# A change to a kernel

A Trainium2 kernel in raw Bass. Each change is traced through the code before it is run; then its result is given, and at the end why.

## The inputs

From the reference program:

~~~python
D_MODEL = 1024
BATCH = 1
SEQ = 256
DEPTH = 2
PLE_DIM = 256
SC_WIDTH = 512
SC_CONV = 3
GLA_HEADS = 4
GLA_DK = 64
GLA_DV = 128
GLA_GATE_RANK = 16
GLA_TAU = 16.0
GLA_CHUNK = 64
MLA_HEADS = 4
MLA_NOPE = 128
MLA_ROPE = 64
MLA_V = 128
MLA_Q_RANK = 256
MLA_KV_RANK = 128
ROPE_THETA = 10000.0
Q_BLOCK = 128
N_GROUPS = 8
EXPERTS_PER_GROUP = 8
N_EXPERTS = N_GROUPS * EXPERTS_PER_GROUP
TOP_K = 2
EXPERT_HIDDEN = 256
MOE_BLOCK = 128
DN_ALPHA = (2 * DEPTH) ** 0.25
DN_BETA = (8 * DEPTH) ** -0.25
LN_EPS = 1e-5
RMS_EPS = 1e-6
GLA_QK = GLA_HEADS * GLA_DK
GLA_VW = GLA_HEADS * GLA_DV
MLA_QK = MLA_NOPE + MLA_ROPE
MLA_VW = MLA_HEADS * MLA_V
IN_SPLIT_SIZES = (SC_WIDTH, SC_WIDTH, SC_WIDTH,
                  GLA_QK, GLA_QK, GLA_VW, GLA_GATE_RANK, GLA_VW,
                  MLA_Q_RANK, MLA_KV_RANK, MLA_ROPE,
                  D_MODEL, D_MODEL, D_MODEL)
BR_WIDTH = SC_WIDTH + GLA_VW + MLA_VW
kernel_name = "hybrid_conv_gla_mla_hmoe_deepnorm"
~~~

The reference program's inputs, by name, type and shape:

~~~text
x: float32 [1, 256, 1024]
p: float32 [2, 1, 256, 256]
positions: int32 [1, 256]
ln0_g: float32 [1024]
ln0_b: float32 [1024]
w_in: float32 [2, 1024, 6608]
w_conv: float32 [2, 3, 512]
w_gla_gate: float32 [2, 16, 256]
b_gla_gate: float32 [2, 256]
gla_norm_g: float32 [2, 128]
mla_q_norm_g: float32 [2, 256]
mla_kv_norm_g: float32 [2, 128]
w_uq: float32 [2, 256, 768]
w_ukv: float32 [2, 128, 1024]
w_br: float32 [2, 1536, 1024]
w_o: float32 [2, 1024, 1024]
ln1_g: float32 [2, 1024]
ln1_b: float32 [2, 1024]
w_grp: float32 [2, 1024, 8]
b_grp: float32 [2, 8]
w_exp: float32 [2, 1024, 8, 8]
b_exp: float32 [2, 8, 8]
w_gate: float32 [2, 64, 1024, 256]
w_up: float32 [2, 64, 1024, 256]
w_down: float32 [2, 64, 256, 1024]
ln2_g: float32 [2, 1024]
ln2_b: float32 [2, 1024]
w_ple_gate: float32 [2, 1024, 1024]
b_ple_gate: float32 [2, 1024]
w_ple_up: float32 [2, 256, 1024]
ln3_g: float32 [2, 1024]
ln3_b: float32 [2, 1024]
~~~

## The kernel

This version passes the check below. Parts that the changes do not touch are left out, as marked.

~~~python
from contextlib import ExitStack
import numpy as np
import concourse.bass as bass
from concourse import mybir
F32 = mybir.dt.float32
I32 = mybir.dt.int32
U32 = mybir.dt.uint32
ALU = mybir.AluOpType
ACT = mybir.ActivationFunctionType
AX = mybir.AxisListType
D, SEQ, DEPTH, PLE = 1024, 256, 2, 256
T, K = SEQ // 128, D // 128
SC, GH, DK, DV, LR, CH = 512, 4, 64, 128, 16, 64
TAU = 16.0
MH, NOPE, ROPE, MV, QR, KVR = 4, 128, 64, 128, 256, 128
# ... lines 16 to 28 left out
RING = 12
SLOT = 2048
GROUPS = NE // 4
OVER = 16
ALLG = GROUPS + OVER // 4
ROUND = 2
JOBS = ["xT0_lo", "xT0_hi", "xT1_lo", "xT1_hi", "lat", "gr", "gqk", "vecT", "glr", "z", "latT", "krT", "gv", "qn",
        "qr", "kn", "vv", "ktT", "ab", "qrT", "AT", "sc0", "kv0", "kv2", "sc1", "ac", "ax", "pT0", "pT1", "glao",
        "yc"]
# ... lines 38 to 48 stand in the diff
assert len(JOBS) % 4 == 0
JOBS_OF = [len([j for j in JOBS[p::4] if j != "none"]) for p in range(4)]
# ... lines 51 to 58 stand in the diff
TAIL = ["p", "pup", "pgw0", "pgw1", "pgw2", "pgw3", "bple", "ln2", "ln3"]
TAIL0 = MOE0 + MOE_UNITS
PER_LAYER = TAIL0 + len(TAIL)
OVERG = OVER // 4
MID = GROUPS // 2
SIG, MERGED, EARLY, LATE, XSLOT = RING + 1, RING, RING + 2, RING + 8, RING + 9
SLOTS = RING + 10
def plan():
    order, last, landings, over_landings, layers = list(range(RING)), {}, {}, {}, []
# ... lines 68 to 75 stand in the diff
            slots += gate[s % 2] + up[s % 2] + down[s % 2]
        slots += [r[0], r[1], r[2], r[3], r[6], r[7], r[8], r[9], r[10]]
        prev, land, over = [], [], []
        for i in range(RING, SLOTS):
            last[i] = None
        for q, slot in enumerate(slots):
            prev.append(last.get(slot))
            last[slot] = 1 + L * PER_LAYER + q
            table = over_landings if MOE0 + 12 * MID <= q < MOE0 + 12 * (MID + OVERG) else landings
            table[slot] = table.get(slot, 0) + 1
            land.append(landings.get(slot, 0))
            over.append(over_landings.get(slot, 0))
# ... lines 88 to 91 left out
PLAN = plan()
SMALL_LOADS = 17
IDLE = {"first LayerNorm": 3, "first x": 1, "first xT": 1, "second tile": 1, "second x": 2, "router": 1, "first P": 1, "second LayerNorm": 6}
ROUND_LINKS, OVER_LINKS, TABLE_LINKS = 0, 0, 15
PAIRS = (MID - 2) // 2
def build(nc, a):
    ctx = ExitStack()
    with ctx:
        def sb(name, shape, dt=F32):
            return ctx.enter_context(nc.sbuf_tensor(name, shape, dt))
        def sem(name):
            return ctx.enter_context(nc.semaphore(name))
        ring = sb("ring", [128, RING, SLOT])
        x = sb("x", [128, T, D])
        xT = sb("xT", [128, K, SEQ])
        ident = sb("ident", [128, 128])
# ... lines 108 to 134 left out
        S = sb("scratch", [128, NS])
        used = [0]
        def area(n):
            o = used[0]
            used[0] += n
            assert used[0] <= NS, used[0]
            return o
        def v2(o, *dims):
            n = int(np.prod(dims))
            ap = S[:, o:o + n]
            if len(dims) == 1:
                return ap
            if len(dims) == 2:
                return ap.rearrange("p (a b) -> p a b", a=dims[0])
# ... lines 149 to 156 stand in the diff
        bcum = v2(oM + 2048, 2, SEQ)
        E3 = v2(oM + 2560, 2, SEQ)
        ktF = v2(oM + 3072, 2, SEQ)
        ke = v2(oM + 3584, 2, SEQ)
# ... lines 161 to 186 stand in the diff
        oQ = area(1024)
        qnT = v2(oQ, MH, SEQ)
        ycT = v2(oQ, MH, SEQ)
        oK = area(1024)
        knT = v2(oK, MH, SEQ)
        ybT = v2(oK, GH, SEQ)
        inv = v2(oK + 128, ROPE // 2)
        posf = v2(oK + 512, T)
        posi = v2(oK + 520, T).bitcast(I32)
# ... lines 196 to 201 stand in the diff
        Pw = [v2(area(256), T, 128) for _ in range(2)]
        NR = 4 * (ALLG + 1)
        rankx = v2(area(T * NR), T, NR)
        wx = v2(area(T * NR), T, NR)
        nov = v2(area(NE), NE)
        cum = v2(area(NE), NE)
        ov = v2(area(4 * OVER), 4, OVER)
        cnt = v2(area(NE), NE)
        assert used[0] <= slot0
        xgT = pads[:, 0:1024].rearrange("p (k n) -> p k n", k=K)
# ... lines 212 to 229 left out
        full = [sem(f"job_full{p}") for p in range(4)]
        free = [sem(f"job_free{p}") for p in range(4)]
        landed = [sem(f"landed{i}") for i in range(SLOTS)]
        over_landed = [sem(f"over_landed{i}") for i in range(SLOTS)]
        ring_free = sem("ring_free")
        x_ready = sem("x_ready")
        small = sem("small_loads")
        pre = [sem("first_x0"), sem("first_x1")]
        pre_pos, pre_vec = sem("first_positions"), sem("first_vec")
        x_begun = sem("x_begun")
        ln0_full, lnT_ready, xfinal = sem("ln0_full"), sem("lnT_ready"), sem("x_final")
        wgg_zero = sem("wgg_zero")
        inv_ready, pads_zero = sem("inv_ready"), sem("pads_zero")
        consts, ident_ready = sem("consts"), sem("ident_ready")
        dve_chain, act_chain = sem("dve_chain"), sem("act_chain")
        pool_chain = sem("pool_chain")
        ev = {n: sem(n) for n in (
            "lat_squares lat_normed kr_ready zabs_ready lnz_ready "
            "bcum_ready exps_ready gla_in_ready ktF_ready qr_ready "
            "ya_ready max0_ready exp0_ready "
# ... lines 250 to 255 stand in the diff
        h_full, silu_ready, h_ready = sem("h_full"), sem("silu_ready"), sem("h_ready")
        ht_full, ht_ready = sem("ht_full"), sem("ht_ready")
        y_full, y_ready, y_high = sem("y_full"), sem("y_ready"), sem("y_high")
        combined = sem("combined")
        out_done = sem("out_done")
        passed = sem("waits_passed")
        power_in, power_out = sem("power_in"), sem("power_out")
        eps_added, gained = sem("eps_added"), sem("gained")
        weights_ready = sem("weights_ready")
        def bank(p, i=0):
            return 2 * (p % 4) + i
        def job(name):
            n = JOBS.index(name)
            return n % 4, len([j for j in JOBS[n % 4:n:4] if j != "none"])
        def pair(name):
            p = job(name)[0]
            return ps[:, 2 * p:2 * p + 2, :].rearrange("p a b -> p (a b)")
        def half(name, i):
            return ps[:, 2 * job(name)[0] + i, :]
        def wait_full(eng, name, L):
            p, i = job(name)
            eng.wait_ge(full[p], L * JOBS_OF[p] + (i + 1))
# ... lines 278 to 280 left out
        def wait_read(eng, name, L):
            p, i = job(name)
            eng.wait_ge(free[p], L * JOBS_OF[p] + (i + 2))
        def unit_pos(name):
            return UNITS.index(name) if name in UNITS else TAIL0 + TAIL.index(name)
# ... lines 286 to 292 left out
        def unit(name, L):
            return slot_ap(PLAN[L]["slots"][unit_pos(name)])
        def wait_unit(eng, name, L):
            q = unit_pos(name)
            eng.wait_ge(landed[PLAN[L]["slots"][q]], 16 * PLAN[L]["land"][q])
# ... lines 298 to 302 left out
        def once(eng, name, L):
            eng.wait_ge(ev[name], L + 1)
        def alone(eng):
            eng.sem_inc(passed, 1)
# ... lines 307 to 309 left out
            def link(self, ins):
                self.c += 1
                ins.then_inc(self.s, 1)
                self.eng.wait_ge(self.s, self.base + self.c)
        def xT_turn(L, rnd, t):
            return 6 * L + 2 * rnd + t + 1
        def power(L, what, t=0):
# ... lines 317 to 320 left out
        def _(sp):
            def issue(q, L, src, dst):
                wait_slot(q, L)
                sp.dma_start(dst, src).then_inc(landed[PLAN[L]["slots"][q]], 16)
            def wait_slot(q, L):
                slot, prev = PLAN[L]["slots"][q], PLAN[L]["prev"][q]
                if prev is not None:
                    sp.wait_ge(ring_free, prev + 1)
                elif slot == XSLOT:
# ... lines 330 to 340 stand in the diff
            def rows_unit(q, L, w, r0, nk, c0, nc_):
                dst = slot_ap(PLAN[L]["slots"][q])[:, 0:nk * nc_].rearrange("p (k n) -> p k n", k=nk)
                issue(q, L, w_rows(w, L, r0, nk, c0, nc_), dst)
            def small_loads(L):
                sp.wait_ge(x_ready, 6 * L + 1)
                sp.dma_start(wlr[:, :, :], a["w_in"][L:L + 1, :, C_LR:C_LR + LR]
# ... lines 347 to 365 left out
            for L in range(DEPTH):
                for q, name in enumerate(UNITS):
                    if q == 4:
                        if L == 0:
                            sp.dma_start(slot_ap(PLAN[0]["carried"]), a["ln0"].rearrange("g d -> (g d)").unsqueeze(0)
                                         .to_broadcast([128, 2 * D])).then_inc(landed[PLAN[0]["carried"]], 16)
# ... lines 372 to 390 left out
                def load(q, n, experts, arrived, step=None, skipped=0):
                    slot, w = PLAN[L]["slots"][q + n], (a["w_gate"], a["w_up"], a["w_down"])[n // 4]
                    if skipped:
                        sp.wait_ge(ring_free, PLAN[L]["prev"][q + n] + 1 - skipped)
                    elif step is None:
                        wait_slot(q + n, L)
                    else:
                        sp.wait_ge(ring_free, step + (PLAN[L]["prev"][q + n] + 1))
                    alone(sp)
                    src = w[bass.ds(experts[n % 4], 1), :, :]
                    src = src.rearrange("e (p k) n -> p (e k n)", k=K) if n < 8 else \
                        src.rearrange("e (p c) n -> p (e c n)", c=2)
                    sp.dma_start(slot_ap(slot), src).then_inc(arrived[slot], 16)
# ... lines 404 to 436 left out
                with sp.Else():
                    load_part(MID, GATE_UP, None, 12 * OVERG)
                    load_part(MID - 1, DOWN_HI)
                    sp.sem_inc(ring_free, 12 * OVERG)
                    for q in range(MOE0 + 12 * MID, MOE0 + 12 * (MID + OVERG)):
                        sp.sem_inc(over_landed[PLAN[L]["slots"][q]], 16)
# ... lines 443 to 468 left out
        def _(pool):
            for sm in (*free, x_ready):
                pool.sem_inc(sm, 1)
# ... lines 472 to 477 left out
            pool.memset(ident[:, :], 0.0).then_inc(pool_chain, 1)
# ... lines 479 to 490 left out
            def rsqrt(out, ms, eps, n):
                pool.tensor_scalar(out, ms, eps, None, ALU.add).then_inc(eps_added, 1)
                pool.wait_ge(eps_added, n)
                pool.tensor_tensor(out, out, minus_half[:, 0:out.shape[1]], ALU.pow).then_inc(power_out, 1)
            def gain_and_bias_of_second_tile(L):
                v = unit("ln1", L).rearrange("p (g d) -> p g d", g=2)
                wait_unit(pool, "ln1", L)
                for part in ("lo", "hi"):
                    wait_full(pool, f"x1T1_{part}", L)
                pool.tensor_tensor(x[:, 1, :], x[:, 1, :], v[:, 0, :], ALU.mult).then_inc(gained, 1)
                pool.wait_ge(gained, L + 1)
                pool.tensor_tensor(x[:, 1, :], x[:, 1, :], v[:, 1, :], ALU.add).then_inc(xfinal, 1)
# ... lines 503 to 534 left out
        def _(pe):
            mm = pe.matmul
            def start_job(name, L):
                wait_free(pe, name, L)
            def end_job(name, ins):
                ins.then_inc(full[job(name)[0]], 1)
            def fm(name, units, L, nk=K, rhs=None, m_of=None):
                for un in units:
                    wait_unit(pe, un, L)
                start_job(name, L)
                per = nk // len(units)
                w = [unit(un, L).rearrange("p (k n) -> p k n", k=per) for un in units]
                out = pair(name)
                for m in range(4):
                    for k in range(nk):
                        ins = mm(out[:, m * SEQ:m * SEQ + SEQ], w[k // per][:, k % per, m * 128:m * 128 + 128],
                                 rhs[:, k, :], start=(k == 0), stop=(k == nk - 1))
                        if m == 0 and k == 0:
                            flush(ins)
                end_job(name, ins)
                pe_release(len(units))
            def tm_tile(name, units, L, ncols, t):
                if t == 0:
                    for un in units:
                        wait_unit(pe, un, L)
# ... lines 560 to 573 left out
            def pe_release(n):
                pending[0] += n
            def flush(ins):
                if pending[0]:
                    ins.then_inc(ring_free, pending[0])
                    pending[0] = 0
# ... lines 580 to 582 left out
            def transposes_of_x(prefix, rnd, L, t):
                for n, part in enumerate(("lo", "hi")):
                    name = f"{prefix}{t}_{part}"
                    start_job(name, L)
                    if n == 0:
                        pe.wait_ge(x_ready, xT_turn(L, rnd, t) + 1)
                    for kk in range(4):
                        k = 4 * n + kk
                        ins = pe.transpose(half(name, 0)[:, kk * 128:kk * 128 + 128],
                                           x[:, t, k * 128:k * 128 + 128], ident[:, :])
                        if kk == 0:
                            flush(ins)
                    end_job(name, ins)
            def wait_xT(prefix, L, t):
                for part in ("lo", "hi"):
                    wait_read(pe, f"{prefix}{t}_{part}", L)
            def tm_quarter(name, unit_names, lhsT, L, t, n, between=None):
                start_job(name, L)
                for k in range(K):
                    if (t, n) == (0, 0) and k % 2 == 0:
                        wait_unit(pe, unit_names[k // 2], L)
                    w = unit(unit_names[k // 2], L).rearrange("p (k n) -> p k n", k=2)
                    ins = mm(half(name, 0), lhsT[:, k, 128 * t:128 * t + 128], w[:, k % 2, n * 512:n * 512 + 512],
                             start=(k == 0), stop=(k == K - 1))
                    if k == 0:
                        flush(ins)
                    if between is not None and k == K // 2 - 1:
                        between()
                end_job(name, ins)
# ... lines 612 to 614 left out
            pe.transpose(ps[:, 6, 0:16], ln0rows, ident[0:16, 0:16]).then_inc(ln0_full, 1)
# ... lines 616 to 619 left out
            for L in range(DEPTH):
                wait_xT("xT", L, 0)
# ... lines 622 to 625 left out
                wait_xT("xT", L, 1)
# ... lines 627 to 669 left out
                first = True
                for h in range(MH):
                    for k in range(2):
                        ins = mm(pair("qn")[:, h * SEQ:h * SEQ + SEQ], wuq[:, k, h, 0:NOPE], cqT[:, k, :],
                                 start=(k == 0), stop=(k == 1))
                        if first:
                            flush(ins)
                            first = False
# ... lines 678 to 736 left out
                wait_read(pe, "ktT", L)
# ... lines 738 to 767 left out
                for t in range(T):
                    for h in range(GH):
                        o = half("glao", t)[:, h * 128:h * 128 + 128]
                        ins = mm(o, ATm[:, t, h, :], vg[:, t, h * 128:h * 128 + 128], start=True, stop=True,
                                 skip_group_check=True)
# ... lines 773 to 782 left out
                start_job("yc", L)
                for h in range(MH):
                    o = h * SEQ
                    ins = mm(pair("yc")[:, o:o + SEQ], vm[:, 0, h * 128:h * 128 + 128], pT0[:, h, :],
                             start=True, stop=True, skip_group_check=True)
                    if h == 0:
                        flush(ins)
                    ins = mm(pair("yc")[:, o + 128:o + 256], vm[:, 1, h * 128:h * 128 + 128], pT1[:, h, :],
                             start=False, stop=True, skip_group_check=True)
                end_job("yc", ins)
                def yb_transposes():
                    wait_read(pe, "glao", L)
                    start_job("ybT", L)
                    for h in range(GH):
                        for t in range(T):
                            o = h * SEQ + t * 128
                            ins = pe.transpose(pair("ybT")[:, o:o + 128], rs[:, t, h, :], ident[:, :])
# ... lines 800 to 832 stand in the diff
                    start_job(f"logit{t}", L)
                    for k in range(K):
                        ins = mm(half(f"logit{t}", 0)[:, 0:NLG], xT[:, k, 128 * t:128 * t + 128], wr[:, k, :],
                                 start=(k == 0), stop=(k == K - 1))
                        if k == 0:
                            flush(ins)
                    end_job(f"logit{t}", ins)
                def begin_acc(t):
                    start_job(f"acc{t}", L)
                    pe.wait_ge(xfinal, xT_turn(L, 1, t))
                    for n in range(2):
                        ins = mm(half(f"acc{t}", n), alpha_ident, x[:, t, 512 * n:512 * n + 512],
                                 start=True, stop=True, skip_group_check=True)
                        if n == 0:
                            flush(ins)
                    return ins
                once(pe, "alpha_ready", L)
                begin_acc(0)
                logits(0)
                transposes_of_x("x1T", 1, L, 1)
# ... lines 853 to 871 left out
                def slot_of(s, n, arrived, count, step):
                    q = MOE0 + 12 * s + n
                    turn = 16 * PLAN[L][count][q]
                    slot = PLAN[L]["slots"][q]
                    pe.wait_ge(arrived[slot], turn if isinstance(step, int) else step * (16 if n < 10 else 32) + turn)
# ... lines 877 to 887 left out
                def gate_up(s, arrived, count, step=0, first=False, between=None):
                    for i in range(2):
                        w = [slot_of(s, 4 * i + j, arrived, count, step).rearrange("p (k n) -> p k n", k=K)
                             for j in range(4)]
                        for k in range(K):
                            for j in range(4):
# ... lines 894 to 896 left out
                                if i == 0 and k == 0 and j == 0 and not first:
                                    ins.then_inc(ring_free, 1)
                                if i == 1 and k == K - 1 and j == 2:
                                    ins.then_inc(ring_free, 3)
                        if i == 0:
                            ins.then_inc(ring_free, 4)
# ... lines 903 to 905 left out
                def hidden_transposes(c):
                    pe.wait_ge(h_ready, c)
                    for cc in range(2):
                        ins = pe.transpose(ps[:, 3, 128 * cc:128 * cc + 128], hperm[:, cc, :], ident[:, :])
                        if cc == 0:
                            ins.then_inc(ring_free, 1)
# ... lines 912 to 918 left out
                def down(s, arrived, count, step=0):
                    w = [slot_of(s, 8 + j, arrived, count, step).rearrange("p (c n) -> p c n", c=2) for j in range(4)]
                    for n in range(2):
                        for cc in range(2):
                            for j in range(4):
                                ins = mm(ps[32 * j:32 * j + 32, n, :], hT[:, cc, 32 * j:32 * j + 32],
                                         w[j][:, cc, n * 512:n * 512 + 512], start=(cc == 0), stop=(cc == 1))
                                if n == 1 and cc == 1 and j == 2:
                                    ins.then_inc(ring_free, 3)
                    ins.then_inc(y_full, 1)
                def combine(c, alone_behind=False, ends=False):
# ... lines 930 to 932 left out
                    for t in range(T):
                        for n in range(2):
                            ins = mm(half(f"acc{t}", n), PwT[:, 128 * t:128 * t + 128],
                                     ysb[:, n * 512:n * 512 + 512], start=False, stop=True, skip_group_check=True)
                            if alone_behind and t == 0 and n == 0:
                                ins.then_inc(ring_free, 1)
# ... lines 939 to 997 left out
                with pe.Else():
                    pe.drain()
                    for sm in (gathered, pwt_full, h_full, ht_full, y_full, combined):
                        pe.sem_inc(sm, OVERG)
# ... lines 1002 to 1031 left out
        def _(act):
            ch = Chain(act, act_chain)
            link = ch.link
            def done(name, ins):
                ins.then_inc(free[job(name)[0]], 1)
            def copy_out(name, L, dst, src):
                wait_full(act, name, L)
                done(name, act.copy(dst, src))
            for t in range(T):
                act.dma_start(x[:, t, :], a["x"][0, 128 * t:128 * t + 128, :]).then_inc(pre[t], 16)
            act.sem_inc(x_begun, 1)
# ... lines 1043 to 1060 left out
            for L in range(DEPTH):
# ... lines 1062 to 1098 left out
                copy_out("gv", L, vg.rearrange("p a n -> p (a n)"), pair("gv"))
                copy_out("qn", L, qnT.rearrange("p a n -> p (a n)"), pair("qn"))
                copy_out("kn", L, knT.rearrange("p a n -> p (a n)"), pair("kn"))
                copy_out("ab", L, yaT.rearrange("p a n -> p (a n)"), pair("ab"))
                copy_out("qrT", L, qrT.rearrange("p a n -> p (a n)"), pair("qrT")[:, 0:512])
                for t, sct in ((0, sc0), (1, sc1)):
                    once(act, f"max{t}_ready", L)
                    for h in range(MH):
                        ins = act.activation(sct[:, h, :], sct[:, h, :], ACT.Exp, scale=SCALE,
                                             bias=st[:, 24 + 4 * t + h:25 + 4 * t + h],
                                             accum_out=st[:, 32 + 4 * t + h:33 + 4 * t + h])
                    ins.then_inc(ev[f"exp{t}_ready"], 1)
                copy_out("ac", L, ac.rearrange("p a n -> p (a n)"), pair("ac"))
                copy_out("pT0", L, pT0.rearrange("p a n -> p (a n)"), pair("pT0"))
                copy_out("pT1", L, pT1.rearrange("p a n -> p (a n)"), pair("pT1")[:, 0:512])
                wait_full(act, "glao", L)
# ... lines 1115 to 1139 stand in the diff
                    act.wait_ge(xfinal, xT_turn(L, 1, t))
                    return act.copy(xT[:, :, 128 * t:128 * t + 128], x[:, t, :].rearrange("p (q k) -> p k q", k=K))
                xT_low("x1T", L, 1, vecT[:, 17:33])
                permuted(0)
                permuted(1).then_inc(ev["xp_ready"], 1)
                once(act, "gmax_ready", L)
# ... lines 1146 to 1149 left out
                once(act, "dtop_ready", L)
# ... lines 1151 to 1185 left out
                with act.Else():
                    act.drain()
                    for sm in (xg_a, silu_ready, ht_ready, y_ready):
                        act.sem_inc(sm, OVERG)
                section(MID + OVERG)
                copy_out("pTr", L, pT.rearrange("p a n -> p (a n)"), pair("pTr")[:, 0:512])
                copy_out("pu0", L, pus[:, 0, :, :].rearrange("p t n -> p (t n)"), pair("pu0"))
                xT_low("x2T", L, 0, vecT[:, 33:49])
                copy_out("pu1", L, pus[:, 1, :, :].rearrange("p t n -> p (t n)"), pair("pu1"))
                xT_low("x2T", L, 1, vecT[:, 33:49])
                for t in range(T):
                    for n in range(2):
                        if (t, n) == (1, 1) and L + 1 < DEPTH:
                            xT_low("xT", L + 1, 0, lnT)
                        wait_read(act, f"pg{t}{n}", L)
                        act.activation(pgs[:, n, t, :], pgs[:, n, t, :], ACT.Sigmoid).then_inc(pgs_sig, 1)
        @block.vector
        def _(dve):
            ch = Chain(dve, dve_chain)
            link = ch.link
            def done(name, ins):
# ... lines 1207 to 1212 stand in the diff
                dve.bn_aggr(mv[:, t, :], st6[:, t, :, :]).then_inc(power_in, 1)
            def normalise_x(src, L, what, t):
                dve.wait_ge(power_out, power(L, what, t))
                dve.tensor_scalar(x[:, t, :], src[:, t, :], mv[:, t, 0:1], rstd[:, t:t + 1],
                                  ALU.subtract, ALU.mult).then_inc(x_ready, 1)
            def gain_and_bias(v, L, rnd, t):
                dve.wait_ge(x_ready, xT_turn(L, rnd, t) + 1)
                link(dve.tensor_tensor(x[:, t, :], x[:, t, :], v[:, 0, :], ALU.mult))
                dve.tensor_tensor(x[:, t, :], x[:, t, :], v[:, 1, :], ALU.add).then_inc(xfinal, 1)
                dve.wait_ge(xfinal, xT_turn(L, rnd, t))
            def rows(slot):
                return slot_ap(slot).rearrange("p (g d) -> p g d", g=2)
            def rows_of(name, L):
                return unit(name, L).rearrange("p (g d) -> p g d", g=2)
            def rows_ln3(L):
                return rows_of("ln3", L - 1) if L else rows(PLAN[0]["carried"])
            def xT_high(prefix, L, t, gb):
                name = f"{prefix}{t}_hi"
                wait_full(dve, name, L)
                for k in range(4, K):
# ... lines 1233 to 1266 left out
            for L in range(DEPTH):
# ... lines 1268 to 1346 left out
                wait_full(dve, "ktT", L)
                ins = dve.tensor_copy(kt.rearrange("p t i n -> p (t i n)"), pair("ktT")[:, 0:512])
# ... lines 1349 to 1355 left out
                def mask_and_max(t, name, sct, n):
                    wait_full(dve, name, L)
                    src = pair(name)[:, 0:MH * n].rearrange("p (h n) -> p h n", h=MH)
# ... lines 1359 to 1367 left out
                def normalise(t, sct, n):
# ... lines 1369 to 1372 left out
                    signal(f"soft{t}_ready", ins)
                wait_read(dve, "qrT", L)
                mask_and_max(0, "sc0", sc0, 128)
                kvp = [half("kv0", 0), half("kv0", 1), half("kv2", 0)]
                wait_full(dve, "kv0", L)
                link(dve.tensor_copy(St[:, 0, :, :].rearrange("p i n -> p (i n)"), kvp[0]))
                for c in (1, 2):
                    if c == 2:
                        wait_full(dve, "kv2", L)
                    for i in range(2):
                        ins = dve.scalar_tensor_tensor(St[:, c, i, :], St[:, c - 1, i, :],
                                                       E1[:, i, 64 * c + 63:64 * c + 64],
                                                       kvp[c][:, i * 256:i * 256 + 256], ALU.mult, ALU.add)
                    if c == 1:
                        done("kv0", ins)
                        wait_read(dve, "kv0", L)
                    else:
                        done("kv2", ins)
# ... lines 1391 to 1396 stand in the diff
                done("ax", ins)
                wait_read(dve, "ax", L)
                for i in range(4):
                    ins = dve.tensor_scalar(ac[:, i, :], u[:, i, 2:SEQ + 2], vecT[:, 8 + i:9 + i], None, ALU.mult)
                link(ins)
                for tap in (1, 0):
                    for i in range(4):
                        ins = dve.scalar_tensor_tensor(ac[:, i, :], u[:, i, tap:SEQ + tap],
                                                       vecT[:, 4 * tap + i:4 * tap + i + 1], ac[:, i, :],
                                                       ALU.mult, ALU.add)
# ... lines 1407 to 1412 stand in the diff
                dve.wait_ge(power_out, power(L, "o"))
                wait_full(dve, "glao", L)
                for t in range(T):
                    for h in range(GH):
                        ins = dve.scalar_tensor_tensor(rs[:, t, h, :], half("glao", t)[:, h * 128:h * 128 + 128],
# ... lines 1418 to 1440 stand in the diff
                    ins = dve.scalar_tensor_tensor(x[:, t, o], x[:, t, o], ALPHA, half(name, 0), ALU.mult, ALU.add)
                    done(name, ins)
                    wait_read(dve, name, L)
                    ln_stats(x, t, n)
                residual(0, 0)
                residual(0, 1)
# ... lines 1447 to 1449 left out
                xT_high("x1T", L, 0, vecT[:, 17:33])
# ... lines 1451 to 1455 left out
                xT_high("x1T", L, 1, vecT[:, 17:33])
                for t in range(T):
                    wait_full(dve, f"logit{t}", L)
                    done(f"logit{t}", dve.tensor_tensor(lg[:, t, :], half(f"logit{t}", 0)[:, 0:NLG], br[:, :], ALU.add))
# ... lines 1460 to 1626 left out
                with dve.Else():
                    dve.drain()
                    for sm, n in ((P_ready, 1), (weights_ready, 1), (xg_d, 1), (pwt_ready, 1), (y_high, 1), (h_ready, 1)):
                        dve.sem_inc(sm, n * OVERG)
                    dve.sem_inc(dve_chain, TABLE_LINKS)
                    dve.sem_inc(ev["table_ready"], 1)
# ... lines 1633 to 1641 left out
                for t in range(T):
# ... lines 1643 to 1647 left out
                    dve.sem_inc(free[job(f"acc{t}")[0]], 1)
# ... lines 1649 to 1704 left out
~~~

## The check

Each version is built for the chip and then run in the instruction-level simulator with its race detector on. The run must end, and the outputs must be finite and agree with the reference within bounds. A version can fail by a data race, a semaphore race, a deadlock, NaN or inf, wrong values, a read of memory that it has not written, or a refusal by the build. The simulator fills memory that was never written with NaN and refuses most reads of bytes that still belong to an earlier tile. The race detector takes semaphore waits and drains, with what follows from them, as order. Queue order serves between TensorE's matmuls and transposes, except in the row-tile case below; on another engine it does not order a compute instruction's write after an earlier compute instruction's read, whatever the distance. It also counts as data races, when nothing orders them, two engines on one PSUM bank and 32-partition quadrant, reads included; two matmuls from different row tiles of one tiling mode into one bank and quadrant; and two Pool instructions in which different Q7 cores both read or both write the same 16 partitions, the cores being counted from each operand's start partition. A wait on an engine's compute instruction covers its earlier compute instructions. Most reads of SBUF or PSUM bytes last written under another tensor's name are refused, padding included.

## Change 1, to the kernel above

~~~diff
--- before.py
+++ after.py
@@ -38,11 +38,10 @@
 BRANCHES = ("a", "c", "b")
 BROW = {"a": 0, "b": 1, "c": 2}
 for _b in BRANCHES:
-    for _h in range(2):
-        JOBS += [f"gate_{_b}{_h}", f"br_{_b}{_h}"]
-        if (_b, _h) == ("a", 0):
-            JOBS += ["ybT"]
-JOBS += ["wo00", "wo01", "wo10", "wo11", "x1T0_lo", "x1T0_hi", "none", "logit0", "x1T1_lo", "x1T1_hi", "none", "none",
+    JOBS += [f"gate_{_b}P", f"gate_{_b}Q", f"br_{_b}0", f"br_{_b}1"]
+    if _b == "a":
+        JOBS += ["ybT"]
+JOBS += ["mT0_lo", "mT0_hi", "mT1_lo", "mT1_hi", "wo00", "wo01", "wo10", "wo11", "x1T0_lo", "x1T0_hi", "none", "logit0", "x1T1_lo", "x1T1_hi", "none", "none",
          "logit1", "rank", "none", "none", "none", "none", "acc0", "acc1"]
 JOBS += ["pu0", "pTr", "x2T0_hi", "pu1", "pg00", "x2T0_lo", "x2T1_hi", "pg10", "none", "x2T1_lo", "pg11", "none",
          "none", "pg01", "none", "none"]
@@ -51,8 +50,7 @@
 UNITS = ["lat0", "lat1", "gr0", "gr1", "gqk0", "gqk1", "gv0", "gv1", "uq", "ukv", "ab0", "ab1", "ac0", "ac1",
          "ax0", "ax1"]
 for _b in BRANCHES:
-    for _h in range(2):
-        UNITS += [f"gate_{_b}{_h}0", f"gate_{_b}{_h}1", f"wbr_{_b}{_h}"]
+    UNITS += [f"gate_{_b}00", f"gate_{_b}10", f"gate_{_b}11", f"gate_{_b}01", f"wbr_{_b}0", f"wbr_{_b}1"]
 UNITS += ["wo_0", "wo_1", "wo_2", "wo_3", "ln1"]
 MOE0 = len(UNITS)
 MOE_UNITS = ALLG * 12
@@ -68,8 +66,8 @@
     last[order[-1]], landings[order[-1]] = 0, 1
     for L in range(DEPTH):
         r = [order[(MOE0 + i) % RING] for i in range(RING)]
-        gate = [[EARLY + j for j in range(4)], [r[6], LATE, r[7], r[8]]]
-        up = [[EARLY + 4, EARLY + 5, r[0], r[1]], [r[9], r[10], SIG, MERGED]]
+        gate = [[EARLY + j for j in range(4)], [r[6], LATE, SIG, MERGED]]
+        up = [[EARLY + 4, EARLY + 5, r[0], r[1]], [r[7], r[8], r[9], r[10]]]
         down = [r[2:6], [r[11], XSLOT, r[4], r[5]]]
         slots = [order[q % RING] for q in range(MOE0)]
         for s in range(ALLG):
@@ -149,8 +147,8 @@
             if len(dims) == 3:
                 return ap.rearrange("p (a b c) -> p a b c", a=dims[0], b=dims[1])
         oM = area(4096)
-        merged = v2(oM, K, SEQ)
-        sig = [v2(oM + 2048, 4, SEQ), v2(oM + 3072, 4, SEQ)]
+        merged = v2(oM, T, D)
+        sig = v2(oM + 2048, T, 2, 512)
         qk = v2(oM, 4, SEQ)
         zb = v2(oM + 1024, 2, SEQ)
         za = v2(oM + 1536, 2, SEQ)
@@ -161,26 +159,30 @@
         oE = area(1024)
         E1 = v2(oE, 2, SEQ)
         E2 = v2(oE + 512, 2, SEQ)
-        kt = v2(area(512), T, 2, 128)
+        oKt = area(512)
+        kt = v2(oKt, T, 2, 128)
         vg = v2(area(1024), T, 512)
         rs = v2(area(1024), T, GH, DV)
-        St = v2(area(1536), 3, 2, 256)
+        oSt = area(1536)
+        St = v2(oSt, 3, 2, 256)
         oL = area(896 + 512 + 256)
         lat = v2(oL, T, LAT)
         cqT = v2(oL + 896, 2, SEQ)
         ckvT = v2(oL + 896 + 512, SEQ)
         pT0 = v2(oL, MH, SEQ)
         pT1 = v2(oL + 1024, MH, 128)
-        krT = v2(area(512), 2, SEQ)
+        vm = v2(area(1024), T, 512)
+        oKr = area(512)
+        krT = v2(oKr, 2, SEQ)
         qrT = v2(area(512), 2, SEQ)
-        vm = v2(area(1024), T, 512)
         oS = area(1536)
         sc0 = v2(oS, MH, 128)
         sc1 = v2(oS + 512, MH, SEQ)
         qr = v2(oS, T, MH, ROPE)
         rope_tmp = [v2(oS + 512 + 256 * i, T, MH, ROPE // 2) for i in range(4)]
         yaT = v2(area(1024), 4, SEQ)
-        ac = v2(area(1024), 4, SEQ)
+        oAc = area(1024)
+        ac = v2(oAc, 4, SEQ)
         u = v2(area(4 * (SEQ + 2)), 4, SEQ + 2)
         slot0 = NS - 9 * SLOT
         assert used[0] == slot0 + 8 * SLOT
@@ -196,6 +198,9 @@
         ln0rows = S[0:16, oK:oK + 128]
         yT = {"a": yaT, "b": ybT, "c": ycT}
         junk = v2(oE, 8, 128)
+        junk_o = v2(oSt, 8, 128)
+        xs = [v2(oE + 512 * i, 4, 128) for i in range(2)] + [v2(oKt + 512 * i, 4, 128) for i in range(2)]
+        ws = {b: [v2(o, SLOT) for o in ((oM, oM + 2048, oL) if b == "a" else (oAc, oKr, oL))] for b in BRANCHES}
         glrT = za[:, 0, :]
         gmask_f = qk[:, 0, 0:128]
         used[0] = 0
@@ -250,6 +255,10 @@
             "soft0_ready max1_ready exp1_ready soft1_ready o_squares "
             "xp_ready gmax_ready gexp_ready dtop_ready etop_ready asg_ready over_ready table_ready "
             "alpha_ready acc_begun cs_ready ang_ready").split()}
+        ws_ready, xs_ready = sem("weight_sums"), sem("x_sums")
+        product_full, product_read = sem("product_full"), sem("product_read")
+        sig_ready = sem("sig_ready")
+        gate_summed, merged_ready = sem("gate_summed"), sem("merged_ready")
         sig_used, pgs_sig = sem("sig_used"), sem("ple_sigmoid")
         P_ready, gathered, xg_a, xg_d = sem("P_ready"), sem("gathered"), sem("xg_by_act"), sem("xg_by_dve")
         pwt_full, pwt_ready = sem("pwt_full"), sem("pwt_ready")
@@ -330,11 +339,11 @@
                     once(sp, "xp_ready", L)
                     once(sp, "acc_begun", L)
                 elif slot == SIG:
-                    sp.wait_ge(sig_used, 4 * L + 4)
+                    sp.wait_ge(sig_used, 6 * L + 6)
                 elif slot == MERGED:
-                    sp.wait_ge(ring_free, 1 + L * PER_LAYER + unit_pos("wo_3") + 1)
+                    wait_full(sp, "mT1_hi", L)
                 elif slot >= RING:
-                    reader = unit_pos("wbr_b1" if slot == LATE else "gate_c11")
+                    reader = unit_pos("wbr_b1" if slot == LATE else f"gate_{BRANCHES[-1]}01")
                     sp.wait_ge(ring_free, 1 + L * PER_LAYER + reader + 1)
             def w_rows(w, L, r0, nk, c0, nc_):
                 return w[L:L + 1, r0:r0 + 128 * nk, c0:c0 + nc_].rearrange("l (k p) n -> p (l k) n", p=128)
@@ -800,33 +809,90 @@
                             if h == 0 and t == 0:
                                 flush(ins)
                     end_job("ybT", ins)
-                for b in BRANCHES:
-                    for h in range(2):
-                        fm(f"gate_{b}{h}", (f"gate_{b}{h}0", f"gate_{b}{h}1"), L, rhs=xT)
-                        if h == 0 and b == "a":
-                            once(pe, "ya_ready", L)
-                        elif h == 0:
-                            wait_read(pe, {"b": "ybT", "c": "yc"}[b], L)
-                        name, un = f"br_{b}{h}", f"wbr_{b}{h}"
-                        wait_unit(pe, un, L)
+                def product(out, lhsT, rhs, more=False, signal=True):
+                    for k in range(4):
+                        ins = mm(out, lhsT[:, k, :], rhs[:, k, :], start=(k == 0 and not more), stop=(k == 3),
+                                 skip_group_check=True)
+                        if k == 0:
+                            flush(ins)
+                    if signal:
+                        ins.then_inc(product_full, 1)
+                    return ins
+                def gate(n, b):
+                    g = 3 * L + n
+                    x11, x12 = xT[:, 0:4, 0:128], xT[:, 4:8, 0:128]
+                    x22 = xT[:, 4:8, 128:256]
+                    w11, w21, w22 = (unit(f"gate_{b}{i}", L).rearrange("p (k n) -> p k n", k=4) for i in ("00", "01", "11"))
+                    t1, t2, t4 = (t_.rearrange("p (k n) -> p k n", k=4) for t_ in ws[b])
+                    t3 = unit(f"gate_{b}10", L).rearrange("p (k n) -> p k n", k=4)
+                    wait_unit(pe, f"gate_{b}00", L)
+                    start_job(f"gate_{b}P", L)
+                    product(half(f"gate_{b}P", 0), x11, w11)
+                    pe.wait_ge(xs_ready, 2 * L + 1)
+                    pe.wait_ge(ws_ready, 4 * g + 2)
+                    product(half(f"gate_{b}P", 1), xs[1], t2)
+                    start_job(f"gate_{b}Q", L)
+                    product(half(f"gate_{b}Q", 0), xs[0], t1)
+                    pe.wait_ge(xs_ready, 2 * L + 2)
+                    pe.wait_ge(ws_ready, 4 * g + 3)
+                    product(half(f"gate_{b}Q", 1), xs[2], t3)
+                    wait_unit(pe, f"gate_{b}01", L)
+                    pe.wait_ge(product_read, 3 * g + 1)
+                    end_job(f"gate_{b}P", product(half(f"gate_{b}P", 0), x12, w21, True, False))
+                    wait_unit(pe, f"gate_{b}11", L)
+                    pe.wait_ge(product_read, 3 * g + 2)
+                    product(half(f"gate_{b}Q", 0), xs[3], w22, True)
+                    pe.wait_ge(ws_ready, 4 * g + 4)
+                    pe.wait_ge(product_read, 3 * g + 3)
+                    end_job(f"gate_{b}Q", product(half(f"gate_{b}Q", 1), x22, t4, True, False))
+                    pe_release(4)
+                def branch(b, t, h):
+                    wait_unit(pe, f"wbr_{b}{h}", L)
+                    w = unit(f"wbr_{b}{h}", L).rearrange("p (k n) -> p k n", k=4)
+                    if h == 0:
+                        start_job(f"br_{b}{t}", L)
+                    for k in range(4):
+                        ins = mm(half(f"br_{b}{t}", h), yT[b][:, k, 128 * t:128 * t + 128], w[:, k, :],
+                                 start=(k == 0), stop=(k == 3))
+                        if k == 0:
+                            flush(ins)
+                    if h == 1:
+                        end_job(f"br_{b}{t}", ins)
+                def merged_transposes(t):
+                    pe.wait_ge(merged_ready, 2 * L + t + 1)
+                    for n, part in enumerate(("lo", "hi")):
+                        name = f"mT{t}_{part}"
                         start_job(name, L)
-                        w = unit(un, L).rearrange("p (k n) -> p k n", k=4)
-                        for m in range(4):
-                            for k in range(4):
-                                ins = mm(pair(name)[:, m * SEQ:m * SEQ + SEQ], w[:, k, m * 128:m * 128 + 128],
-                                         yT[b][:, k, :], start=(k == 0), stop=(k == 3))
-                                if m == 0 and k == 0:
-                                    flush(ins)
+                        for kk in range(4):
+                            k = 4 * n + kk
+                            ins = pe.transpose(half(name, 0)[:, kk * 128:kk * 128 + 128],
+                                               merged[:, t, k * 128:k * 128 + 128], ident[:, :])
+                            if kk == 0:
+                                flush(ins)
                         end_job(name, ins)
-                        pe_release(1)
-                        if h == 0 and b == "a":
-                            yb_transposes()
-                pe.wait_ge(sig_used, 4 * L + 3)
+                for n, b in enumerate(BRANCHES):
+                    gate(n, b)
+                    if b == "a":
+                        once(pe, "ya_ready", L)
+                    else:
+                        wait_read(pe, {"b": "ybT", "c": "yc"}[b], L)
+                    branch(b, 0, 0)
+                    branch(b, 0, 1)
+                    branch(b, 1, 0)
+                    if n == len(BRANCHES) - 1:
+                        merged_transposes(0)
+                    branch(b, 1, 1)
+                    pe_release(2)
+                    if b == "a":
+                        yb_transposes()
                 wo = [f"wo_{i}" for i in range(4)]
-                tm_quarter("wo00", wo, merged, L, 0, 0, lambda: pe.wait_ge(sig_used, 4 * L + 4))
-                tm_quarter("wo01", wo, merged, L, 0, 1)
-                tm_quarter("wo10", wo, merged, L, 1, 0)
-                tm_quarter("wo11", wo, merged, L, 1, 1, lambda: transposes_of_x("x1T", 1, L, 0))
+                wait_xT("mT", L, 0)
+                tm_quarter("wo00", wo, xT, L, 0, 0)
+                merged_transposes(1)
+                tm_quarter("wo01", wo, xT, L, 0, 1)
+                wait_xT("mT", L, 1)
+                tm_quarter("wo10", wo, xT, L, 1, 0)
+                tm_quarter("wo11", wo, xT, L, 1, 1, lambda: transposes_of_x("x1T", 1, L, 0))
                 pe_release(4)
                 def logits(t):
                     wait_xT("x1T", L, t)
@@ -1115,25 +1181,26 @@
                 for t in range(T):
                     for h in range(GH):
                         i = 40 + 4 * t + h
-                        ins = act.activation(junk[:, 4 * t + h, :], half("glao", t)[:, h * 128:h * 128 + 128], ACT.Square,
+                        ins = act.activation(junk_o[:, 4 * t + h, :], half("glao", t)[:, h * 128:h * 128 + 128], ACT.Square,
                                              scale=DV ** -0.5, accum_out=st[:, i:i + 1])
                 ins.then_inc(ev["o_squares"], 1)
                 copy_out("yc", L, ycT.rearrange("p a n -> p (a n)"), pair("yc"))
-                n = 0
-                once(act, "ya_ready", L)
-                for b in BRANCHES:
-                    for h in range(2):
-                        name = f"gate_{b}{h}"
-                        wait_full(act, name, L)
-                        if n in (2, 3):
-                            wait_read(act, f"br_{BRANCHES[0]}{n - 2}", L)
-                        elif n > 3:
-                            act.wait_ge(sig_used, 4 * L + (n - 3))
-                        done(name, act.activation(sig[n % 2].rearrange("p a n -> p (a n)"), pair(name), ACT.Sigmoid))
-                        if n == 0:
-                            copy_out("ybT", L, ybT.rearrange("p a n -> p (a n)"), pair("ybT"))
-                        n += 1
+                for n, b in enumerate(BRANCHES):
+                    wait_full(act, f"gate_{b}P", L)
+                    if L + n:
+                        act.wait_ge(sig_used, 6 * L + 2 * n)
+                    done(f"gate_{b}P", act.activation(sig[:, 0, 0, :], half(f"gate_{b}P", 0), ACT.Sigmoid))
+                    for i, (t, h) in enumerate(((1, 1), (0, 1), (1, 0))):
+                        act.wait_ge(gate_summed, 3 * (3 * L + n) + i + 1)
+                        ins = act.activation(sig[:, t, h, :], sig[:, t, h, :], ACT.Sigmoid)
+                        if i > 0:
+                            ins.then_inc(sig_ready, 1)
+                    if b == "a":
+                        copy_out("ybT", L, ybT.rearrange("p a n -> p (a n)"), pair("ybT"))
                 act.mul(alpha_ident, ident[:, :], ALPHA).then_inc(ev["alpha_ready"], 1)
+                for t in range(T):
+                    copy_out(f"mT{t}_lo", L, xT[:, 0:4, 128 * t:128 * t + 128],
+                             half(f"mT{t}_lo", 0).rearrange("p (k n) -> p k n", k=4))
                 xT_low("x1T", L, 0, vecT[:, 17:33])
                 def permuted(t):
                     wait_full(act, f"logit{t}", L)
@@ -1207,6 +1274,8 @@
                 ins.then_inc(free[job(name)[0]], 1)
             def signal(name, ins):
                 ins.then_inc(ev[name], 1)
+            def alone_inc(s_):
+                dve.sem_inc(s_, 1)
             def ln_stats(src, t, h):
                 link(dve.bn_stats(st6[:, t, h, :], src[:, t, 512 * h:512 * h + 512]))
             def moments(t):
@@ -1391,6 +1460,31 @@
                 normalise(0, sc0, 128)
                 mask_and_max(1, "sc1", sc1, SEQ)
                 normalise(1, sc1, SEQ)
+                def x_sums(first):
+                    x11, x12 = xT[:, 0:4, 0:128], xT[:, 4:8, 0:128]
+                    x21, x22 = xT[:, 0:4, 128:256], xT[:, 4:8, 128:256]
+                    if first:
+                        link(dve.tensor_tensor(xs[0], x21, x22, ALU.add))
+                        ins = dve.tensor_tensor(xs[1], xs[0], x11, ALU.subtract)
+                    else:
+                        dve.tensor_tensor(xs[2], x11, x21, ALU.subtract)
+                        ins = dve.tensor_tensor(xs[3], x12, xs[1], ALU.subtract)
+                    ins.then_inc(xs_ready, 1)
+                    dve.wait_ge(xs_ready, 2 * L + (1 if first else 2))
+                def weight_sum(n, b, i):
+                    g = 3 * L + n
+                    w11, w12, w21, w22 = (unit(f"gate_{b}{j}", L) for j in ("00", "10", "01", "11"))
+                    t1, t2, t4 = ws[b]
+                    out, in0, in1 = ((t1, w12, w11), (t2, w22, t1), (w12, w22, w12), (t4, w21, t2))[i]
+                    for j in (("00", "10"), ("11",), (), ("01",))[i]:
+                        wait_unit(dve, f"gate_{b}{j}", L)
+                    dve.tensor_tensor(out, in0, in1, ALU.subtract).then_inc(ws_ready, 1)
+                    dve.wait_ge(ws_ready, 4 * g + i + 1)
+                wait_read(dve, "ktT", L)
+                for i in range(3):
+                    if i == 1:
+                        x_sums(True)
+                    weight_sum(0, "a", i)
                 wait_read(dve, "ac", L)
                 wait_full(dve, "ax", L)
                 ins = dve.tensor_tensor(u[:, :, 2:SEQ + 2], ac, pair("ax").rearrange("p (a n) -> p a n", a=4), ALU.mult)
@@ -1407,6 +1501,8 @@
                     link(ins)
                 wait_read(dve, "ab", L)
                 signal("ya_ready", dve.tensor_tensor(yaT, yaT, ac, ALU.mult))
+                wait_full(dve, "glao", L)
+                x_sums(False)
                 wait_read(dve, "gr", L)
                 link(dve.tensor_tensor(rs.rearrange("p t h n -> p (t h) n"), rs.rearrange("p t h n -> p (t h) n"),
                                        gnorm[:, :].unsqueeze(1).to_broadcast([128, T * GH, DV]), ALU.mult))
@@ -1418,23 +1514,62 @@
                                                        st[:, 40 + 4 * t + h:41 + 4 * t + h], rs[:, t, h, :],
                                                        ALU.mult, ALU.mult)
                 done("glao", ins)
-                n = 0
-                for b in BRANCHES:
-                    for h in range(2):
-                        name = f"br_{b}{h}"
-                        wait_read(dve, f"gate_{b}{h}", L)
+                wait_full(dve, "yc", L)
+                weight_sum(0, "a", 3)
+                def read(n, i, ins):
+                    ins.then_inc(product_read, 1)
+                    dve.wait_ge(product_read, 3 * (3 * L + n) + i)
+                def summed(ins):
+                    ins.then_inc(gate_summed, 1)
+                def wait_product(n, i):
+                    dve.wait_ge(product_full, 5 * (3 * L + n) + i)
+                for n, b in enumerate(BRANCHES):
+                    pa, pb = half(f"gate_{b}P", 0), half(f"gate_{b}P", 1)
+                    pc, pd = half(f"gate_{b}Q", 0), half(f"gate_{b}Q", 1)
+                    u2, g11 = sig[:, 1, 0, :], sig[:, 1, 1, :]
+                    wait_product(n, 1)
+                    read(n, 1, dve.tensor_copy(u2, pa))
+                    wait_product(n, 2)
+                    link(dve.tensor_tensor(u2, u2, pb, ALU.add))
+                    wait_product(n, 3)
+                    read(n, 2, dve.tensor_tensor(g11, u2, pc, ALU.add))
+                    wait_product(n, 4)
+                    ins = dve.tensor_tensor(g11, g11, pd, ALU.add)
+                    read(n, 3, ins)
+                    alone_inc(gate_summed)
+                    if n + 1 < len(BRANCHES):
+                        weight_sum(n + 1, BRANCHES[n + 1], 0)
+                        weight_sum(n + 1, BRANCHES[n + 1], 1)
+                        weight_sum(n + 1, BRANCHES[n + 1], 2)
+                    wait_product(n, 5)
+                    summed(dve.tensor_tensor(sig[:, 0, 1, :], u2, pc, ALU.add))
+                    wait_full(dve, f"gate_{b}Q", L)
+                    ins = dve.tensor_tensor(u2, u2, pd, ALU.add)
+                    done(f"gate_{b}Q", ins)
+                    wait_read(dve, f"gate_{b}Q", L)
+                    alone_inc(gate_summed)
+                    if n + 1 < len(BRANCHES):
+                        weight_sum(n + 1, BRANCHES[n + 1], 3)
+                    for t in range(T):
+                        name = f"br_{b}{t}"
                         wait_full(dve, name, L)
-                        src = pair(name).rearrange("p (a n) -> p a n", a=4)
-                        dst = merged[:, 4 * h:4 * h + 4, :]
-                        if n < 2:
-                            done(name, dve.tensor_tensor(dst, sig[n % 2], src, ALU.mult))
-                        else:
-                            ins = dve.tensor_tensor(sig[n % 2], sig[n % 2], src, ALU.mult)
+                        dve.wait_ge(sig_ready, 2 * (3 * L + n) + t + 1)
+                        sg = sig[:, t, :, :].rearrange("p h n -> p (h n)")
+                        if n == 0:
+                            ins = dve.tensor_tensor(merged[:, t, :], sg, pair(name), ALU.mult)
                             done(name, ins)
                             wait_read(dve, name, L)
-                            dve.tensor_tensor(dst, dst, sig[n % 2], ALU.add).then_inc(sig_used, 1)
-                            dve.wait_ge(sig_used, 4 * L + (n - 1))
-                        n += 1
+                        else:
+                            ins = dve.tensor_tensor(sg, sg, pair(name), ALU.mult)
+                            done(name, ins)
+                            wait_read(dve, name, L)
+                            link(dve.tensor_tensor(merged[:, t, :], merged[:, t, :], sg, ALU.add))
+                        alone_inc(sig_used)
+                        if n == len(BRANCHES) - 1:
+                            alone_inc(merged_ready)
+                            wait_full(dve, f"mT{t}_hi", L)
+                            done(f"mT{t}_hi", dve.tensor_copy(xT[:, 4:8, 128 * t:128 * t + 128],
+                                                              half(f"mT{t}_hi", 0).rearrange("p (k n) -> p k n", k=4)))
                 def residual(t, n):
                     name, o = f"wo{t}{n}", slice(512 * n, 512 * n + 512)
                     wait_full(dve, name, L)
~~~

### Trace

1. Hunks in order.
- JOBS: `gate_{b}P`, `gate_{b}Q`, `br_{b}0/1` and `mT*` replace the old gate and branch jobs (PSUM pairs).
- UNITS: gate order becomes 00, 10, 11, 01, then two `wbr`.
- `plan`: SIG, MERGED and r7..r10 change places.
- Scratch: `merged` and `sig` become token-major; `vm` moves before `krT`; offsets get names.
- `junk_o`, `xs` and `ws` are new aliases.
- New semaphores: `ws_ready`, `xs_ready`, `product_full`, `product_read`, `sig_ready`, `gate_summed`, `merged_ready`.
- SP waits for SIG, MERGED and the early slots change.
- PE: `product`, `gate`, `branch`, `merged_transposes`; `wo` reads `xT`.
- ACT: squares go to `junk_o`, sigmoids go by quarter, and it copies `mT*_lo`.
- DVE: `x_sums`, `weight_sum`, the sums over products, the merge and the `mT*_hi` copies.

2. Jobs. `yc` is index 30. Then aP 31, aQ 32, br_a0 33, br_a1 34, ybT 35, cP 36, cQ 37, br_c 38 and 39, bP 40, bQ 41, br_b 42 and 43, mT 44 to 47, wo 48 to 51. The old wo00 was 44, so everything after shifts by exactly 4 and keeps its pair. Pair 3 runs 31, 35, 39, 43, 47 and pair 0 runs 32, 36, 40, 44, 48; PE issues them in that order. `mT0` comes between br_b1's two halves but uses pairs 0 and 1. Closed.

3. Algebra. Old `fm` makes unit `{h}{j}` column half h, K half j, so "10" is W12 and "01" is W21. xs = S1, S2, S3, S4; t1 = W12-W11, t2 = W22-t1, t3 = W22-W12, t4 = W21-t2. P half 0 ends as A11W11+A12W21, which is C11. u2 = P1+P6. g11 = u2+P5+P7 = C22. With Q half 0 now P5+P3, `sig[0,1]` is C12. u2 plus Q half 1 (P7+A22·t4) is C21. The Winograd form is right.

4. Signal counts. Signalled products per gate are P0, P1, Q0, Q1 and the second Q0: five, matching `5 * (3 * L + n) + i`. `product_read` gets three. `gate_summed` gets three, mixing `alone_inc` with `then_inc`. Before the first `alone_inc` DVE waits on its own `product_read`; before the last it waits on `gate_{b}Q`'s `free`, which covers the earlier `summed`. ACT's order (1,1), (0,1), (1,0) matches. Closed.

5. PSUM banks in a gate. PE accumulates into P half 0 after `product_read` 3g+1 (pa copied), into Q half 0 after 3g+2, and into Q half 1 after 3g+3. The read of pb is ordered before 3g+2, and P half 1 is reused later on PE. No bank conflict here.

6. Scratch addresses, from the printed areas: oM 0 to 4096, oE 4096, oKt 5120, vg 5632, rs 6656, oSt 7680, oL 9216, vm 10880, oKr 11904, qrT 12416, oS 12928, yaT 14464, oAc 15488, u 16512 to 17544. `ws` for c and b: t1 15488 to 17536 (ac, u), t2 11904 to 13952 (krT, qrT, sc0, half of sc1), t4 9216 to 11264 (oL and 384 columns of vm). None reaches yaT.

7. Are those regions free when written? t4 of a follows `wait_full(dve, "yc", L)`, after PE's reads of pT0, pT1 and vm. t1 and t2 of c follow the same wait. t1 and t2 of b follow `wait_product(1, 4)`, after PE's products 2 and 3 of c. t4 of the next branch follows `wait_full` of the current Q. Closed.

8. t1 and t2 of a go to oM (qk, ktF, ke and others) before `glao` has run. Could `glao` still read a scaled query from there? The lines 773 to 782 that would show its operands are left out, so this stays undecided.

9. `xs[3]` overlays vg from 5632; `wait_full(dve, "glao", L)` precedes `x_sums(False)`. `junk_o` overlays St, and ACT waits for `glao` first. Closed.

10. Now `sig` against `ws["a"]`. `sig = v2(oM + 2048, T, 2, 512)` puts [t,h] at 2048 + 1024t + 512h. So `u2 = sig[:, 1, 0, :]` is columns 3072 to 3583, and `g11` is 3584 to 4095. `ws["a"]` is `(oM, oM + 2048, oL)`, so t2 of a is 2048 to 4095; as `(k n)` with k=4, its k=2 block is 3072 to 3583. These are the same bytes as `u2`.

11. Who reads t2, and when is `u2` written? In layer 0, branch a, g=0: PE issues `product(half(f"gate_{b}P", 0), x11, w11)`, raising `product_full` to 1. It waits `xs_ready` 1 and `ws_ready` 2, then issues `product(half(f"gate_{b}P", 1), xs[1], t2)`, whose k=2 matmul reads 3072 to 3583 and whose last matmul raises `product_full` to 2. DVE does `wait_product(n, 1)`, that is `product_full` >= 1, then `read(n, 1, dve.tensor_copy(u2, pa))`, writing 3072 to 3583.

12. Does any other wait order the copy after product 2? DVE's earlier waits are `wait_full(dve, "yc", L)`, which precedes gate a on PE, and `weight_sum(0, "a", 3)`, which waits for unit 01 and `ws_ready` from DVE itself. The wait for `product_full` 2 comes only after the copy. In the other direction PE waits `product_read` 1 only after product 2 and both first Q products, so product 2 need not wait for the copy nor the copy for product 2. As the Trainium skill's big picture page says, engines run in parallel and are ordered only through semaphores. An unordered write against a read of SBUF follows.

13. The neighbours: `g11` is written after `wait_product(n, 3)`, past product 2, so it is safe. ACT's `sig[:, 0, 0, :]` waits for `gate_aP`, also safe. DVE's own read of t2 for t4 is waited on. Branches c and b keep t2 at oKr, so they are untouched. Only the first copy of branch a collides, once per layer.

14. Remaining. SIG waits `sig_used` 6L+6, two per branch. MERGED waits `mT1_hi`, after PE has read `merged`. Early slots wait for `gate_b01`, whose release is flushed on branch b's first matmul, after all of gate b. `mT` copies overwrite xT after gate b on PE, and `wo` waits for both parts. No wait cycle appears: DVE's `mT0_hi` wait needs only `merged_ready` and freed pairs 0 and 1.

15. Weighing: the fault that the printed lines prove is DVE's copy into `sig[:, 1, 0, :]`, ordered behind product 1 only, over the block of `t2` that product 2 is reading. It holds on every schedule in layer 0, whatever step 8 hides. The build has no visible reason to refuse and nothing hangs earlier, so the race detector should report a data race in SBUF.

Verdict before the run: it fails with a data race (chance of passing: 3 in 100).

### Result

The version failed with a data race.

~~~text
RaceCondition: Single-core race (core 0)
WRITE(scratch) without proper synchronization with prior op READ(scratch) which is PE instruction #322, but this WRITE is only synchronized with PE instructions through #319.
Prior Instruction I-2661 :  PE Matmult out=[dt.float32@ps_set+3584:[[4096, 128], [1, 512]]] in=[dt.float32@scratch_set+3072:[[19592, 128], [1, 512]], dt.float32@scratch_set+4864:[[19592, 128], [1, 128]]] start_tensor_calc=False stop_tensor_calc=False tile_size=(128, 128) tile_position=(0, 0) 
Current Instruction I-7348 : DVE TensorCopy wait:S[product_full]>=1 out=[dt.float32@scratch_set+3072:[[19592, 128], [1, 512]]] in=[dt.float32@ps_set+3072:[[4096, 128], [1, 512]]]  update:S[product_read]++1
~~~

## Trying a fix

Steps 10 to 12 found it. PE #322 is the k=2 matmul of product 2: it reads `t2` at scratch 3072 and `xs[1]` at 4864. I-7348 is `dve.tensor_copy(u2, pa)`, whose `product_full>=1` orders it only through #319, the end of product 1.

~~~diff
--- before.py
+++ after.py
@@ -1528,7 +1528,6 @@
                     pc, pd = half(f"gate_{b}Q", 0), half(f"gate_{b}Q", 1)
                     u2, g11 = sig[:, 1, 0, :], sig[:, 1, 1, :]
-                    wait_product(n, 1)
+                    wait_product(n, 2)
                     read(n, 1, dve.tensor_copy(u2, pa))
-                    wait_product(n, 2)
                     link(dve.tensor_tensor(u2, u2, pb, ALU.add))
                     wait_product(n, 3)
~~~

The copy then starts after all four matmuls that read `t2`. No count changes. PE needs no `product_read` before product 2, only sums that DVE has already made, so no wait cycle arises. `g11` and the quarter that ACT writes already wait past product 2. The remaining risk is a later fault that this early stop hid, in the reloaded slots, the left-out operands or layer 1. Chance of passing: 80 in 100.

The patched version passed the check.

The patched version passed, which confirms the fault and that nothing behind it failed in the simulator; it was not run on a chip. The patch cures the race and adds more order than needed: in branches c and b, whose `t2` lies at `oKr`, the copy of `pa` also waits for product 2, so its permitted overlap with that product is given up. The rest of the change stands.

## Why change 1 failed

The rule is that of the Trainium skill's big picture page: engines run in parallel and are ordered only by semaphores. Before the change the gate matmuls read only the weight units and `xT`, so none of their operands lay in `sig`, which ACT filled after `wait_full(act, name, L)`; the new `ws["a"]` put one there, and DVE now writes `sig` while the gate's products are still running. A chip is exposed too: the copy can replace weight sums in `t2` before PE reads them. How often it would has not been measured.

The trace in hindsight. The forecast of step 15 was right, for the right cause. Steps 10 to 12 decided it: the columns, the semaphore values and the absent wait agree with the message.

Step 14 is incomplete in "needs only `merged_ready` and freed pairs 0 and 1": on PE `merged_transposes(0)` stands behind `branch(b, 1, 0)`, which also waits for unit `wbr_b0` and, in `start_job`, for pair 3, freed by `br_c1`. Both are met before DVE raises `merged_ready`, so no cycle follows.

Step 8 rested on left-out lines. The patched version keeps those early writes of t1 and t2, so the simulator finds no fault there. Its pass likewise supports the closings of steps 7, 9 and 14.

To carry over. When new operands are laid over a buffer that another engine fills, check for each write that the waits before it, with what follows from them, cover every earlier read of those bytes, not just the instruction whose result is being copied.
